# A change to a kernel

A Trainium2 kernel in raw Bass. Each change is traced through the code before it is run; then its result is given, and at the end why.

## The inputs

From the reference program:

~~~python
D_MODEL = 1024
BATCH = 1
SEQ = 512
DEPTH = 1
DEC_BATCH = 8
DEC_SEQ = 1
PAST_LEN = 4096
PAGE_SIZE = 128
HEAD_DIM = 64
N_HEADS_TOTAL = D_MODEL // HEAD_DIM
N_ATT_HEADS = N_HEADS_TOTAL // 2
N_RWKV_HEADS = N_HEADS_TOTAL - N_ATT_HEADS
ATT_WIDTH = N_ATT_HEADS * HEAD_DIM
RWKV_WIDTH = N_RWKV_HEADS * HEAD_DIM
DIL_PATTERNS = ((128, 1), (512, 4), (2048, 16))
MAX_WIN = max(w for w, _ in DIL_PATTERNS)
Q_BLOCK = 128
DECAY_LORA = max(32, int(round(1.8 * D_MODEL ** 0.5 / 32.0)) * 32)
AAA_LORA = max(32, int(round(1.8 * D_MODEL ** 0.5 / 32.0)) * 32)
GATE_LORA = max(32, int(round(0.6 * D_MODEL ** 0.8 / 32.0)) * 32)
D_FF = 256 * int(round(8 * D_MODEL / 3 / 256))
CONV_W = 3
LN_EPS = 1e-5
GN_EPS = 64e-5
ALPHA = (2.0 * DEPTH) ** 0.25
BETA = (8.0 * DEPTH) ** -0.25
RW_SPLITS = (RWKV_WIDTH, 2 * RWKV_WIDTH, 3 * RWKV_WIDTH, 3 * RWKV_WIDTH + DECAY_LORA, 3 * RWKV_WIDTH + DECAY_LORA + AAA_LORA)
IN_COLS = 3 * ATT_WIDTH + RW_COLS
~~~

The reference program's inputs, by name, type and shape:

~~~text
x_prompt: float32 [1, 512, 1024]
x_sample: float32 [8, 1, 1024]
cache_k_win: float32 [1, 8, 2048, 8, 64]
cache_v_win: float32 [1, 8, 2048, 8, 64]
state_shift: float32 [1, 8, 1024]
state_wkv: float32 [1, 8, 8, 64, 64]
state_conv: float32 [1, 8, 2, 2816]
w_in: float32 [1, 1024, 3360]
mu_shift: float32 [1, 1824]
w0: float32 [1, 512]
w_lora_up: float32 [1, 64, 512]
a0: float32 [1, 512]
a_lora_up: float32 [1, 64, 512]
g_lora_up: float32 [1, 160, 512]
k_k: float32 [1, 512]
k_a: float32 [1, 512]
r_k: float32 [1, 8, 64]
gn_w: float32 [1, 512]
gn_b: float32 [1, 512]
w_out: float32 [1, 1024, 1024]
ln1_g: float32 [1, 1024]
ln1_b: float32 [1, 1024]
w_ffn_in: float32 [1, 1024, 5632]
conv_w: float32 [1, 3, 2816]
conv_b: float32 [1, 2816]
w_ffn_out: float32 [1, 2816, 1024]
ln2_g: float32 [1, 1024]
ln2_b: float32 [1, 1024]
~~~

## The kernel

This version passes the check below. Parts that the changes do not touch are left out, as marked.

~~~python
import math
from contextlib import ExitStack
import numpy as np
import concourse.bass as bass
from concourse import mybir
F32 = mybir.dt.float32
F32R = mybir.dt.float32r
ALU = mybir.AluOpType
ACT = mybir.ActivationFunctionType
AX = mybir.AxisListType.X
P = 128
D = 1024
T = 512
B = 8
HD = 64
H = 8
AW = H * HD
# ... lines 18 to 22 left out
TB = T // P
CC = AW // P
XC = T + 2 * B
# ... lines 26 to 45 left out
J_V, J_K, J_KK, J_R = (3 + i * CC for i in range(4))
N_RW = N_IN - N_ATT
# ... lines 48 to 62 left out
NKV = 3
# ... lines 64 to 69 left out
CH = 64
NCH = T // CH
NLEV = 6
# ... lines 73 to 88 left out
def place(j):
    kind = (j - 3) // CC
    return j if j < 3 else (J_R, J_K, J_V)[kind] + (j - 3) % CC
def shape_constants():
    i = np.arange(P)
    c = {}
    c["ident"] = np.eye(P, dtype=np.float32)
    c["head_sum"] = (i[:, None] // HD == i[None, :] // HD).astype(np.float32)
    c["centre"] = c["ident"] - c["head_sum"] / HD
    c["ones32"] = np.ones((P, 32), np.float32)
    c["hsel"] = (np.arange(32)[None, :] == i[:, None] // HD).astype(np.float32) / HD
    g4 = np.arange(4)
    c["gsel"] = (i[:, None, None] == 32 * g4[None, :, None] + i[None, None, :] // HD).astype(np.float32)
    c["lsel"] = np.tile((i[:, None, None] == 32 * g4[None, :, None]).astype(np.float32), (1, 1, P))
    k, t = i % CH, np.arange(CH)
    lev = np.zeros((P, NLEV + 1, CH), np.float32)
    for l in range(NLEV):
        row, at = k[:, None] >> l, t[None, :] >> l
        if l == 0:
            row, at = at, row
        lev[:, l] = (row % 2 == 1) & (at == row - 1)
# ... lines 110 to 116 stand in the diff
    c["abias"] = np.where(n > 0, np.log(np.maximum(n, 1)) - slope[:, None, None] * dist, NEG).astype(np.float32)
    far = np.full((NSB, P), -1)
    far[0] = P - i
    far[1, :96] = 512 - 4 * i[:96]
    far[1, 96] = 0
    far[2, :96] = 2048 - 16 * i[:96]
    m = (far <= 128) * 1 + ((far % 4 == 0) & (far <= 512)) * 1 + (far % 16 == 0) * 1
    sb = np.where(far >= 0, np.log(np.maximum(m, 1)) - slope[:, None, None] * far, NEG)
    c["sbias"] = np.tile(sb.reshape(H, NSB * P), (B, 1)).astype(np.float32)
    r = i - 40 * (i // 32)
    c["own_head"] = ((r[:, None] == np.arange(AW)[None, :] // HD) & (r[:, None] < H)).astype(np.float32)
    row = np.arange(32)
    c["ksel"] = (row[None, None, :] == 2 * np.arange(CC)[None, :, None] + (i // HD)[:, None, None]).astype(np.float32)
    c["bsel"] = ((i % 32)[:, None, None] == 2 * np.arange(CC)[None, :, None] + (i // HD)[None, None, :])\
        .astype(np.float32).reshape(P, AW)
    c["quad"] = (i[:, None] // 32 == np.arange(4)).astype(np.float32)
    return c
def layer(nc, a):
    perm = ExitStack()
    def sem(name):
        return perm.enter_context(nc.semaphore(name))
    def sb(stack, name, shape, dt=F32):
        return stack.enter_context(nc.sbuf_tensor(name, shape, dt))
    def gap(stack, name, floats):
        sb(stack, "gap_" + name, [P, floats])
    banks = perm.enter_context(nc.psum_tensor("banks", [P, 8, 512], F32))
# ... lines 143 to 170 left out
    level = sb(mixer, "level", [P, NLEV + 1, CH])
    causal = sb(mixer, "causal", [P, 4 * CH])
    rw = sb(mixer, "rw", [P, N_RW + CC, XC])
# ... lines 174 to 176 left out
    aa = sb(mixer, "aa", [P, CC, XC])
    carry = sb(mixer, "carry", [P, (NCH + 1) * CC * HD])
    cum = carry[:, 0:CC * NCH * (CH + 1)].rearrange("p (c n t) -> p c n t", c=CC, n=NCH)
    st = carry[:, :].rearrange("p (n k) -> p n k", n=NCH + 1)
    refs = sb(mixer, "refs", [P, CC, NCH])
    dec = sb(mixer, "dec", [P, CC, NCH])
# ... lines 183 to 203 left out
    pb2 = ExitStack()
# ... lines 205 to 210 left out
    kv = sb(pb2, "kv", [P, NKV * NSB * AW])
    vt = sb(pb2, "vt", [P, TB, AW])
# ... lines 213 to 215 left out
    qs = sb(pb2, "qs", [P, 2, AW])
    srow = sb(pb2, "srow", [P, 3 * AW])
    sown = srow[:, 0:2 * AW].rearrange("p (g n) -> p g n", g=2)
    sscore = sb(pb2, "sscore", [P, NSB, B * H])
    sprob = sb(pb2, "sprob", [P, NSB, B * H])
    ssoft = qs[0:B * H, 0, 0:NSB * P]
# ... lines 222 to 231 stand in the diff
    nwu = sb(pb2, "nwu", [P, H, 2 * HD])
    mt = sb(pb2, "mt", [P, 2, CC * HD])
    nv = sb(pb2, "nv", [P, 2, CC * HD])
    snew = sb(pb2, "snew", [P, CC * HD])
    gate_up = sb(pb2, "gate_up", [P, 2, AW])
    gsel = sb(pb2, "gsel", [P, 4, P])
    gsq = sb(pb2, "gsq", [P, AW])
    gyc = sb(pb2, "gyc", [P, AW])
    gsb = sb(pb2, "gsb", [P, AW])
    yrow = sb(pb2, "yrow", [B, AW])
    pb2.close()
# ... lines 243 to 246 left out
    gap(pc, "tail", (NLEV + 1) * CH + 4 * CH + P - 34 * FT)
# ... lines 248 to 277 left out
    kv_landed = [sem(f"kv_landed{i}") for i in range(NKV)]
# ... lines 279 to 340 left out
    bo_done = sem("bo_done")
# ... lines 342 to 351 left out
    y_rows_ps = sem("y_rows_ps")
    y_dec = sem("y_dec")
    vt_ps = sem("vt_ps")
    vt_done = sem("vt_done")
    bt_ps = sem("bt_ps")
# ... lines 357 to 362 stand in the diff
    p_ps = sem("p_ps")
    p_done = sem("p_done")
    d_ps = sem("d_ps")
    d_done = sem("d_done")
    b1_ps = sem("b1_ps")
    b1_done = sem("b1_done")
    wu_ps = sem("wu_ps")
    wu_done = sem("wu_done")
# ... lines 371 to 373 left out
    nv_done = sem("nv_done")
    y0_done = sem("y0_done")
    ch_ps = sem("ch_ps")
    st_done = sem("st_done")
    yi_ps = sem("yi_ps")
    yi_done = sem("yi_done")
# ... lines 380 to 419 left out
        def own(signal):
            count[signal.name] = count.get(signal.name, 0) + 1
            engine.wait_ge(signal, count[signal.name])
# ... lines 423 to 429 left out
        return buf[:, 0:CC * w].rearrange("p (c t) -> p c t", c=CC)
    def unit_of(x, u):
        return x[:, :, u * P:(u + 1) * P] if u < TB else x[:, :, T + 1:XC:2]
    def mixed(x, u):
# ... lines 434 to 439 stand in the diff
            n = KT if s < N_IN else k_tiles(s - N_IN)
            if s >= 2:
                sp.wait_ge(w_hi_ready, s - 1)
                if s - 2 < N_IN:
# ... lines 444 to 447 left out
        def bias(h):
            if h >= 2:
                sp.wait_ge(a_biased, H * (h // 2))
            sp.dma_start(abias[:, h % 2, :], a["abias"][h]).then_inc(b_landed[h % 2], 16)
        def keys_of(b):
            r = b % NKV
            if b >= NKV:
                sp.wait_ge(s_red, b - NKV + 1)
# ... lines 456 to 461 left out
        def query(b):
            if b >= 2:
                sp.wait_ge(s_prod, b - 1)
            sp.dma_start(qs[:, b % 2, :], a["q_rows"][b:b + 1, :].broadcast_to([P, AW])).then_inc(q_landed[b % 2], 16)
# ... lines 466 to 560 left out
        sp.wait_ge(st_done, NCH)
        sp.dma_start(a["wkv_out"], st[:, NCH, :]).then_inc(outs, 16)
# ... lines 563 to 576 left out
    def _(pool):
        own = settled(pool)
# ... lines 579 to 590 left out
        def products(b):
            r = b % NKV
            pool.wait_ge(kv_landed[r], 64 * (b // NKV + 1))
# ... lines 594 to 617 left out
        def gate_parts(u):
# ... lines 619 to 624 left out
            pool.tensor_tensor(unit(gw_gate[:, u % 2, 0, :], u), unit(gsb, u),
                               par[:, C_GW:C_GW + CC].unsqueeze(2).broadcast_to([P, CC, w]), ALU.mult).then_inc(gn_g, 1)
# ... lines 627 to 630 left out
        def odd_low(half, i):
# ... lines 632 to 634 left out
            pool.tensor_tensor(x1_lo[:, x, span(half)], z[:, x, span(half)], x1_hi[:, x, span(half)].bitcast(F32),
                               ALU.subtract).then_inc(ln_lo_odd, 1)
# ... lines 637 to 656 left out
    def _(ac):
        own = settled(ac)
        def w_high(s):
# ... lines 660 to 662 left out
            ac.activation(w_hi[:, s % 2, :], w_raw[:, s % 2, :], ACT.Copy).then_inc(w_hi_ready, 1)
            own(w_hi_ready)
        def late_high(l):
# ... lines 666 to 677 left out
            ac.activation(w_at(l)[0][:, 0:n * P], w_raw[:, s % 2, 0:n * P], ACT.Copy).then_inc(w_hi_ready, 1)
# ... lines 679 to 682 left out
        for k in range(KT):
            ac.wait_ge(x_landed[k], 16)
            ac.activation(x_hi[:, k, :], att[:, k, :], ACT.Copy).then_inc(x_hi_ready, 1)
            own(x_hi_ready)
        def evac(s, half):
# ... lines 688 to 704 left out
            ac.activation(out, banks[:, (2 * s + half) % 3, 0:XH], ACT.Copy).then_inc(in_copied, 1)
# ... lines 706 to 718 left out
        def pt_copy(u):
# ... lines 720 to 724 left out
            ac.activation(pt[:, u % 2, 0:n], banks[:, 4 - u % 2, 0:n], ACT.Copy).then_inc(a_pt, 1)
            own(a_pt)
        def att_mix(c):
            ac.wait_ge(a_pv, TB * (c + 1))
            ac.activation(mixa_hi[:, c, 0:T], banks[:, 5, :], ACT.Copy).then_inc(a_mix_hi, 1)
# ... lines 730 to 736 left out
        def key_square(c):
# ... lines 738 to 740 left out
            ac.activation(ksq[:, c % 2, :], rw[:, J_KK + c, :], ACT.Square).then_inc(n_sq, 1)
            own(n_sq)
        def decays(c):
# ... lines 744 to 748 left out
            for i, sign in enumerate((-DEC, DEC)):
                ac.activation(edec[:, i, :, :], cum[:, c, :, :], ACT.Exp, scale=sign).then_inc(edec_done, 1)
                own(edec_done)
        for s in range(N_IN + 1):
# ... lines 753 to 756 left out
            if s == 1:
                ac.wait_ge(rw_ready, 1)
                ac.activation(rw[0:64, J_WA, :], rw[0:64, J_WA, :], ACT.Tanh).then_inc(lo_act, 1)
# ... lines 760 to 785 left out
        def rows_copy(i):
            ac.wait_ge(s_rows_ps, i + 1)
            ac.activation(srow[0:B, i * AW:(i + 1) * AW], banks[0:B, 7, :], ACT.Copy).then_inc(s_rows, 1)
            own(s_rows)
        def vt_copy(tb):
            ac.wait_ge(vt_ps, tb + 1)
            ac.activation(vt[:, tb, :], banks[:, 6, :], ACT.Copy).then_inc(vt_done, 1)
            own(vt_done)
        def x0_copy(n):
# ... lines 795 to 801 stand in the diff
            ac.activation(rhs2[:, :, HD:2 * HD], banks[:, 2, :].rearrange("p (h v) -> p h v", h=H), ACT.Copy)\
                .then_inc(b1_done, 1)
            own(b1_done)
        def wu_copy(n):
            for g, b in enumerate((3, 6)):
                ac.wait_ge(wu_ps, 2 * n + g + 1)
                ac.activation(nwu[:, 4 * g:4 * g + 4, :], banks[:, b, :].rearrange("p (h v) -> p h v", h=4),
                              ACT.Copy, scale=-1.0).then_inc(wu_done, 1)
                own(wu_done)
# ... lines 811 to 817 stand in the diff
                ac.activation(yy[:, :, q * CH:(q + 1) * CH],
                              banks[:, b, 256:512].rearrange("p (c t) -> p c t", c=CC), ACT.Copy)\
                    .then_inc(y0_done, 1)
                own(y0_done)
        def token_copy(n):
            for i in range(3):
                ac.wait_ge(bt_ps, 3 * n + i + 1)
                if i < 2:
                    ac.activation((atok if i == 0 else ktok)[:, :], banks[:, 6, :], ACT.Copy).then_inc(bt_done, 1)
                else:
                    ac.activation(rhs2[:, :, 0:HD], banks[:, 6, :].rearrange("p (h k) -> p h k", h=H), ACT.Copy)\
                        .then_inc(bt_done, 1)
                own(bt_done)
        ac.wait_ge(ga_done, 1)
        ac.activation(gath[:, :, 1, :], gath[:, :, 1, :], ACT.Exp, scale=-DEC).then_inc(ga_exp, 1)
        own(ga_exp)
        ac.wait_ge(ends_in, 2 * CC)
        ac.activation(dec[:, :, :], dec[:, :, :], ACT.Exp, scale=DEC).then_inc(ends_done, 1)
# ... lines 836 to 843 left out
        ac.activation(sixr[:, :], banks[0:6 * B, 7, :], ACT.Copy).then_inc(ga_row, 1)
# ... lines 845 to 847 left out
        for c in range(CC):
            ac.wait_ge(bo_done, c + 1)
            ac.activation(rw[:, J_V + c, :], rw[:, J_V + c, :], ACT.Identity, bias=col(C_GB + c)).then_inc(vb_done, 1)
            own(vb_done)
        ac.wait_ge(att_left, 16)
# ... lines 853 to 864 stand in the diff
                    own(s_prob)
                if n == TB - 1:
                    ac.activation(rw[:, J_G:J_G + 2, :], rw[:, J_G:J_G + 2, :], ACT.Sigmoid).then_inc(lo_act, 1)
                    own(lo_act)
# ... lines 869 to 872 left out
        def gate_copy(u):
# ... lines 874 to 877 left out
            ac.activation(gsb[:, 0:w], banks[:, 5, 0:w], ACT.Copy).then_inc(gn_gs, 1)
# ... lines 879 to 893 left out
        def gn_high(u):
            ac.wait_ge(gn_o, u + 1)
            ac.activation(mixed(mixb_hi, u), unit(gyc, u), ACT.Copy).then_inc(gn_hi, 1)
# ... lines 897 to 944 left out
        def ln_root(half):
            ac.wait_ge(n_sum, SQ_L + KT // 2 * (half + 1))
            ac.activation(lst[:, 1, :], banks[:, (3, 7)[half], Q:2 * Q], ACT.Sqrt,
                          bias=col(C_EPS), scale=1.0 / D).then_inc(n_root, 1)
# ... lines 949 to 967 left out
        for f in range(FT):
# ... lines 969 to 986 left out
            ac.activation(h_hi[:, f, :], hh[:, :], ACT.Copy).then_inc(h_hi_ready, 1)
# ... lines 988 to 1019 left out
    def _(ve):
        own = settled(ve)
        chain = [0]
        def link(ins):
            chain[0] += 1
            ins.then_inc(dve, 1)
            ve.wait_ge(dve, chain[0])
        def tt(out, a0, a1, op):
            return ve.tensor_tensor(out, a0, a1, op)
        def stt(out, a0, s, a1, op0, op1):
            return ve.scalar_tensor_tensor(out, a0, s, a1, op0, op1)
        def w_low(s):
            ve.wait_ge(w_hi_ready, s + 1)
            tt(w_lo[:, s % 2, :], w_raw[:, s % 2, :], w_hi[:, s % 2, :].bitcast(F32), ALU.subtract).then_inc(w_lo_ready, 1)
            own(w_lo_ready)
        w_low(0)
        for k in range(KT):
            ve.wait_ge(x_hi_ready, k + 1)
            tt(x_lo[:, k, :], att[:, k, :], x_hi[:, k, :].bitcast(F32), ALU.subtract).then_inc(x_lo_ready, 1)
# ... lines 1039 to 1044 left out
        def shift(s):
# ... lines 1046 to 1051 left out
            stt(out, out, col(C_MU + j), cur, ALU.mult, ALU.add).then_inc(rw_ready, 1)
            own(rw_ready)
        def soft(u):
# ... lines 1055 to 1061 left out
            stt(x, banks[:, 6 + u % 2, 0:n], HD ** -0.5, abias[:, h % 2, T - n:T], ALU.mult, ALU.add).then_inc(a_biased, 1)
# ... lines 1063 to 1065 left out
        def scale(u):
# ... lines 1067 to 1071 left out
        def mix_lo(c):
            ve.wait_ge(a_mix_hi, c + 1)
            tt(mixa_lo[:, c, 0:T], banks[:, 5, :], mixa_hi[:, c, 0:T].bitcast(F32), ALU.subtract).then_inc(a_mix_lo, 1)
            own(a_mix_lo)
        def key_in(c):
            ve.tensor_scalar(rw[:, J_KK + c, :], rw[:, J_K + c, :], col(C_KK + c), None, ALU.mult).then_inc(kk_in, 1)
            own(kk_in)
        def decay_sums(c):
# ... lines 1080 to 1085 left out
            tt(x, x, refs[:, c, :].unsqueeze(2).broadcast_to([P, NCH, CH + 1]), ALU.subtract).then_inc(ends_in, 1)
            own(ends_in)
            link(tt(dec[:, c, 0:NCH - 1], cum[:, c, 1:NCH, 0], cum[:, c, 0:NCH - 1, CH], ALU.subtract))
            ve.tensor_scalar(dec[:, c, NCH - 1:NCH], cum[:, c, NCH - 1:NCH, CH], -1.0, None, ALU.mult).then_inc(ends_in, 1)
            own(ends_in)
        def key_norm(c):
# ... lines 1092 to 1095 left out
            tt(kk2, kk2, banks[:, b:b + 2, 0:XH], ALU.mult).then_inc(kk_ap, 1)
# ... lines 1097 to 1100 left out
        def transform(c):
            link(stt(yy[:, c, :], rw[:, J_R + c, :], col(C_RK + c), rw[:, J_K + c, :], ALU.mult, ALU.mult))
            ve.wait_ge(edec_done, 2 * c + 2)
            for x, e in ((rw[:, J_KK + c, 0:T], edec[:, 0, :, 0:CH]), (rw[:, J_R + c, 0:T], edec[:, 0, :, 1:CH + 1]),
                         (aa[:, c, 0:T], edec[:, 1, :, 1:CH + 1]), (rw[:, J_K + c, 0:T], edec[:, 1, :, 1:CH + 1])):
                x = x.rearrange("p (n t) -> p n t", t=CH)
                tt(x, x, e, ALU.mult).then_inc(qb_done, 1)
                own(qb_done)
        for s in range(N_IN + 1):
# ... lines 1110 to 1119 left out
            if s == 7:
# ... lines 1121 to 1124 left out
                link(ve.reciprocal(knorm[:, :], knorm[:, :]))
                tt(kbig[:, :].rearrange("p (g t) -> p g t", g=4), knorm[:, :].unsqueeze(1).broadcast_to([P, 4, SUM]),
                   par[:, C_QUAD:C_QUAD + 4].unsqueeze(2).broadcast_to([P, 4, SUM]), ALU.mult).then_inc(n_inv, 1)
# ... lines 1128 to 1135 left out
            if 0 <= k < TICKS:
                for p in range(2):
                    soft(2 * k + p)
                for p in range(2):
                    scale(2 * k + p)
            if s in S_SHAPE:
                transform(S_SHAPE.index(s))
        for q, src in ((0, rw[:, J_R:J_R + CC]), (2, rw[:, J_K:J_K + CC]), (3, rw[:, J_V:J_V + CC]),
                       (4, rw[:, J_KK:J_KK + CC]), (5, aa)):
# ... lines 1145 to 1183 stand in the diff
                q = 2 * n + j
                tt(mt[:, j, :].rearrange("p (c k) -> p c k", c=CC),
                   banks[:, b, 0:256].rearrange("p (c k) -> p c k", c=CC),
                   eye.unsqueeze(1).broadcast_to([P, CC, CH]), ALU.add).then_inc(mr_done, 1)
                own(mr_done)
                r = rw[:, J_R:J_R + CC, q * CH:(q + 1) * CH]
                tt(r, r, banks[:, b, 256:512].rearrange("p (c t) -> p c t", c=CC), ALU.add).then_inc(mr_done, 1)
# ... lines 1191 to 1203 stand in the diff
            ve.wait_ge(y0_done, 2 * n + 2)
            skip = CH if n == 0 else 0
            y = yy[:, :, n * P + skip:n * P + P]
            tt(y, y, banks[:, 2, :].rearrange("p (c t) -> p c t", c=CC)[:, :, skip:P], ALU.add).then_inc(yi_done, 1)
            own(yi_done)
        def bonus(c):
            ve.wait_ge(bo_ps, c + 1)
            ve.wait_ge(vt_done, TB)
            v = rw[:, J_V + c, :].rearrange("p (a b) -> p a b", a=2)
            tt(v, banks[:, 2:4, 0:XH], v, ALU.mult).then_inc(bo_done, 1)
            own(bo_done)
        def s_score(b):
            r = b % NKV
            ve.wait_ge(s_prod, b + 1)
            ve.tensor_reduce(sscore[:, :, b * H:(b + 1) * H],
                             kv[:, r * NSB * AW:(r + 1) * NSB * AW].rearrange("p (t h d) -> p t h d", t=NSB, d=HD),
                             AX, ALU.add).then_inc(s_red, 1)
            own(s_red)
        def s_shifted():
            ve.wait_ge(s_st, 1)
            ve.wait_ge(late_landed, 32)
            link(stt(ssoft, banks[0:B * H, 7, 0:NSB * P], HD ** -0.5, sbias[:, :], ALU.mult, ALU.add))
            ve.tensor_reduce(sstat[:, 0:1], ssoft, AX, ALU.max, negate=True).then_inc(s_max, 1)
            own(s_max)
        def s_scaled():
            ve.wait_ge(s_exp, 1)
            link(ve.reciprocal(sstat[:, 2:3], sstat[:, 1:2]))
            ve.tensor_scalar(ssoft, ssoft, sstat[:, 2:3], None, ALU.mult).then_inc(s_prn, 1)
            own(s_prn)
        def own_heads(g):
            ve.wait_ge(own_landed, 16)
            ve.wait_ge(s_pv, NSB * (g + 1))
            tt(sown[:, g, :], banks[:, 7, :], low_up[:, :], ALU.mult).then_inc(s_own, 1)
            own(s_own)
        def state_sum(i):
            if i == 0:
                ve.wait_ge(sw_a, 1)
            else:
                ve.wait_ge(sw_a, 7)
            ve.tensor_reduce(ssa[:, i, :], swt[:, :, :], AX, ALU.add).then_inc(sw_y if i else sw_sa, 1)
            own(sw_y if i else sw_sa)
# ... lines 1245 to 1282 stand in the diff
                .then_inc(z_ready, 1)
            own(z_ready)
        def rwkv_sum(half, m):
            ve.wait_ge(o_ps, (Z_A, Z_B)[half] + m + 1)
            tt(z[:, m, span(half)], z[:, m, span(half)], banks[:, 2 * (m % 2), 0:TH], ALU.add).then_inc(z_ready, 1)
            own(z_ready)
        def gn_gted(u):
            ve.wait_ge(n_sq, SQ_G + u + 1)
            ve.wait_ge(gn_g, 2 * u + 1)
            tt(unit(gyc, u), unit(banks[:, 4, :], u), unit(gw_gate[:, u % 2, 0, :], u), ALU.mult).then_inc(gn_ya, 1)
# ... lines 1293 to 1300 left out
        def gn_out(u):
# ... lines 1302 to 1304 left out
            tt(unit(gyc, u), unit(gyc, u), unit(gw_gate[:, u % 2, 1, :], u), ALU.add).then_inc(gn_o, 1)
            own(gn_o)
        def gn_low(u):
            ve.wait_ge(gn_hi, u + 1)
            tt(mixed(mixb_lo, u), unit(gyc, u), mixed(mixb_hi, u).bitcast(F32), ALU.subtract).then_inc(gn_lo, 1)
# ... lines 1310 to 1314 left out
        tt(mixa_lo[:, :, T:TC], banks[:, 7, 0:CC * B].rearrange("p (c b) -> p c b", c=CC),
           mixa_hi[:, :, T:TC].bitcast(F32), ALU.subtract).then_inc(s_mix_lo, 1)
# ... lines 1317 to 1370 left out
        def ln_centre(half, i):
            ve.wait_ge(ln_mb, half + 1)
            x = z[:, 2 * i:2 * i + 2, span(half)]
            tt(x, x, across(1), ALU.subtract).then_inc(ln_c, 1)
# ... lines 1375 to 1421 left out
        for f in range(FT):
# ... lines 1423 to 1435 left out
            stt(cv[:, 0:n], g[:, 0:n], col(C_CW + f), cv[:, 0:n], ALU.mult, ALU.add).then_inc(cv_ready, 1)
# ... lines 1437 to 1443 left out
            tt(h_lo[:, f, :], hh[:, :], h_hi[:, f, :].bitcast(F32), ALU.subtract).then_inc(h_lo_ready, 1)
            own(h_lo_ready)
        def down_sum(m):
# ... lines 1447 to 1449 left out
            stt(z2, z2, ALPHA, banks[:, b:b + 2, 0:TH], ALU.mult, ALU.add).then_inc(z_ready, 1)
# ... lines 1451 to 1459 left out
        for c in range(KT - 1):
            x = z[:, c, :].rearrange("p (a b) -> p a b", a=2)
            tt(x, x, shift2, ALU.subtract).then_inc(ln_c, 1)
            own(ln_c)
        x = z[:, KT - 1, :].rearrange("p (a b) -> p a b", a=2)
        stt(x, x, ALPHA, shift2, ALU.mult, ALU.subtract).then_inc(ln_c, 1)
        own(ln_c)
        def l2_last(half):
            ve.wait_ge(late_used, (2 * FT + len(DOWN) * (KT - 1)) + half + 1)
            tt(z[:, KT - 1, span(half)], z[:, KT - 1, span(half)], banks[:, 2 + half, 0:TH], ALU.add)                .then_inc(z_ready, 1)
# ... lines 1470 to 1512 left out
    def _(pe):
        def mm(out, l, r, start=True, stop=True):
            return pe.matmul(out, l, r, start=start, stop=stop)
# ... lines 1516 to 1628 left out
        def vt_rows(tb):
            if tb == 0:
                pe.wait_ge(rw_ready, N_RW)
            else:
                pe.wait_ge(vt_done, tb)
            for c in range(CC):
                ins = pe.transpose(banks[:, 6, c * P:(c + 1) * P], rw[:, J_V + c, tb * P:tb * P + P], ident[:, :])
            ins.then_inc(vt_ps, 1)
        def gathered():
            pe.wait_ge(ga_done, 6)
            pe.wait_ge(ga_exp, 1)
            pe.wait_ge(s_rows, 3)
            for c in range(CC):
                ins = pe.transpose(banks[0:6 * B, 7, c * P:(c + 1) * P], gath[:, c, :, :].rearrange("p q b -> p (q b)"),
                                   ident[:, :])
            ins.then_inc(ga_ps, 1)
        def bonus(c):
            if c == 0:
                pe.wait_ge(late_landed, 32)
                pe.wait_ge(sc_done, 4)
            else:
                pe.wait_ge(bo_done, c)
# ... lines 1651 to 1653 left out
        def decode_scores():
            pe.wait_ge(s_red, B)
            pe.wait_ge(ga_row, 1)
            for t in range(NSB):
                ins = pe.transpose(banks[0:B * H, 7, t * P:(t + 1) * P], sscore[:, t, :], ident[:, :])
            ins.then_inc(s_st, 1)
# ... lines 1660 to 1665 left out
        def decode_values(v):
            g, t = divmod(v, NSB)
            landed = (4, 8, 16)[v // 2] if v % 2 == 0 else (8, 12, 16)[v // 2]
            pe.wait_ge(s_prob, 1)
            pe.wait_ge(vs_landed[v % 2], 16 * landed)
            if v == NSB:
                pe.wait_ge(s_own, 1)
            for j in range(4):
                ins = mm(banks[32 * j:32 * j + 32, 7, :], sprob[:, t, 32 * g:32 * g + 32],
                         kv[:, (v % 2) * 4 * AW + j * AW:(v % 2) * 4 * AW + (j + 1) * AW], t == 0, t == NSB - 1)
            ins.then_inc(s_pv, 1)
        def decode_sums():
            pe.wait_ge(s_own, 2)
            for g in range(2):
                for c in range(CC):
                    ins = mm(banks[:, 7, c * B + 4 * g:c * B + 4 * g + 4], sown[:, g, c * P:(c + 1) * P],
                             par[:, C_QUAD:C_QUAD + 4])
            ins.then_inc(s_sum, 1)
        def head(h):
# ... lines 1685 to 1717 stand in the diff
                if l == 1:
                    pe.wait_ge(x0_done, 2 * n + g + 1)
                else:
                    pe.wait_ge(d_done, k - 1)
# ... lines 1722 to 1780 stand in the diff
            pe.wait_ge(mr_done, 4 * (q // 2) + 4)
            for c in range(CC):
                for p in range(2):
                    ins = mm(banks[rows(p), 3, c * HD:(c + 1) * HD], mt[rows(p), q % 2, c * HD:(c + 1) * HD],
                             st[rows(p), q, c * HD:(c + 1) * HD])
            ins.then_inc(ch_ps, 1)
        def state_outputs(n):
            pe.wait_ge(mr_done, 4 * n + 4)
            pe.wait_ge(y0_done, 2 * n + 2)
            pe.wait_ge(st_done, 2 * n + 1)
            for j in range(2):
# ... lines 1792 to 1794 left out
                for c in range(CC):
                    for p in range(2):
                        ins = mm(banks[rows(p), 2, c * P + j * CH:c * P + (j + 1) * CH], st[rows(p), q, c * HD:(c + 1) * HD],
                                 rw[rows(p), J_R + c, q * CH:(q + 1) * CH])
            ins.then_inc(yi_ps, 1)
        def to_tokens(n, i):
            if i >= 1:
                pe.wait_ge(bt_done, 3 * n + i)
            elif n == 0:
                pe.wait_ge(vt_done, TB)
            else:
                pe.wait_ge(y0_done, 2 * n - 1)
            x = (aa[:, 0:CC, :], rw[:, J_K:J_K + CC, :], rw[:, J_KK:J_KK + CC, :])[i]
            for c in range(CC):
                ins = pe.transpose(banks[:, 6, c * P:(c + 1) * P], x[:, c, n * P:n * P + P], ident[:, :])
            ins.then_inc(bt_ps, 1)
        pe.wait_ge(in_copied, 2 * N_IN)
        pe.wait_ge(a_biased, UNITS)
# ... lines 1813 to 1862 stand in the diff
        def parts(out, l, c0, count, hi, lo, cols, first, last, beside=None):
            wh, wl = w_at(l)
            for k in range(count):
                c = slice((c0 + k) * P, (c0 + k + 1) * P)
                xh, xl = hi(k)[:, cols], lo(k)[:, cols]
                mm(out, wh[:, c], xh, first and k == 0, False)
                mm(out, wh[:, c], xl, False, False)
                ins = mm(out, wl[:, c], xh, False, last and k == count - 1)
# ... lines 1871 to 1892 left out
        def gate(u):
# ... lines 1894 to 1900 left out
            tok = slice(u * P, (u + 1) * P) if u < TB else slice(T + 1, XC, 2)
# ... lines 1902 to 1906 left out
        def gn_centre(u):
            if u < TB:
                pe.wait_ge(yi_done, u + 1)
# ... lines 1910 to 1913 left out
            mm(unit(banks[:, 4, :], u), centre[:, :], unit_of(yy, u)).then_inc(gn_c, 1)
# ... lines 1915 to 1984 left out
        def ln_sum(half, c):
            pe.wait_ge(z_ready, (Z_A, Z_B)[half] + c + 1)
            if (half, c) == (0, 0):
                pe.wait_ge(st_done, NCH)
# ... lines 1989 to 2161 left out
def kernel(**inputs):
# ... lines 2163 to 2180 left out
    rows = [mu_tiles] + [w[n].reshape(-1, P) for n in
                         ("w0", "a0", "k_k", "k_a", "r_k", "gn_w", "gn_b", "ln1_g", "ln1_b", "ln2_g", "ln2_b",
                          "conv_w", "conv_b")]
# ... lines 2184 to 2215 left out
    new = slice(T + 1, XC, 2)
# ... lines 2217 to 2223 left out
~~~

## The check

Each version is built for the chip and then run in the instruction-level simulator with its race detector on. The run must end, and the outputs must be finite and agree with the reference within bounds. A version can fail by a data race, a semaphore race, a deadlock, NaN or inf, wrong values, a read of memory that it has not written, or a refusal by the build. The simulator fills memory that was never written with NaN and refuses most reads of bytes that still belong to an earlier tile.

## Change 1, to the kernel above

~~~diff
--- before.py
+++ after.py
@@ -110,7 +110,7 @@
     lev[:, NLEV] = k[:, None] == t[None, :]
     c["level"] = lev
     before, upto = k[:, None] < t[None, :], k[:, None] <= t[None, :]
-    c["causal"] = np.concatenate([before, upto, before, upto], 1).astype(np.float32)
+    c["causal"] = np.concatenate([before, upto, before, lev[:, 0]], 1).astype(np.float32)
     dist = (T - P) + i[:, None] - np.arange(T)[None, :]
     n = (dist >= 0) * ((dist <= 128) * 1 + (dist % 4 == 0) * 1 + (dist % 16 == 0) * 1)
     slope = 2.0 ** -np.arange(1, H + 1)
@@ -222,10 +222,10 @@
     sbias = sb(pb2, "sbias", [B * H, NSB * P])
     sstat = sb(pb2, "sstat", [B * H, 4])
     head_sum = sb(pb2, "head_sum", [P, P])
-    ms = sb(pb2, "ms", [P, 2, H, 4 * CH])
+    ms = sb(pb2, "ms", [P, 2, H, 3 * CH])
+    lower = sb(pb2, "lower", [P, H, 2, CH])
     xx = sb(pb2, "xx", [P, H, 2, CH])
     xf = sb(pb2, "xf", [P, H, CH])
-    pm = sb(pb2, "pm", [P, H, CH])
     rhs2 = sb(pb2, "rhs2", [P, H, 2 * HD])
     atok = sb(pb2, "atok", [P, AW])
     ktok = sb(pb2, "ktok", [P, AW])
@@ -357,6 +357,7 @@
     bt_done = sem("bt_done")
     sc_ps = sem("sc_ps")
     sc_done = sem("sc_done")
+    pc_ps = sem("pc_ps")
     xt_done = sem("xt_done")
     x0_ps = sem("x0_ps")
     x0_done = sem("x0_done")
@@ -434,6 +435,10 @@
         return x[:, :, u * P:(u + 1) * P] if u < TB else x[:, :, T:TC]
     def span(half):
         return slice(half * TH, (half + 1) * TH)
+    def post_bank(n, p):
+        return 2 + p if n == 0 else (3, 6)[p]
+    def value_bank(n, p):
+        return 2 + p if n == 0 else (2, 6)[p]
     @block.sync
     def _(sp):
         def weights(s):
@@ -795,7 +800,7 @@
             for g in range(2):
                 ac.wait_ge(x0_ps, 2 * n + g + 1)
                 ac.activation(xx[:, 4 * g:4 * g + 4, 0, :],
-                              banks[:, 4 + g, 0:256].rearrange("p (h s) -> p h s", h=4), ACT.Copy).then_inc(x0_done, 1)
+                              banks[:, 4 * g, 0:256].rearrange("p (h s) -> p h s", h=4), ACT.Copy).then_inc(x0_done, 1)
                 own(x0_done)
         def b1_copy(n):
             ac.wait_ge(b1_ps, n + 1)
@@ -811,7 +816,10 @@
         def ny_copy(n):
             ac.wait_ge(ny_ps, n + 1)
             for j, b in enumerate((6, 2)):
-                ac.activation(nv[:, j, :], banks[:, b, 0:256], ACT.Copy).then_inc(nv_done, 1)
+                for c in range(CC):
+                    x = slice(c * HD, (c + 1) * HD)
+                    ins = ac.activation(nv[:, j, x], banks[:, b, x], ACT.Copy, scale=dec[:, c, 2 * n + j:2 * n + j + 1])
+                ins.then_inc(nv_done, 1)
                 own(nv_done)
             for j, b in enumerate((6, 2)):
                 q = 2 * n + j
@@ -853,12 +861,11 @@
         for n in range(TB):
             if n >= 1:
                 b1_copy(n - 1)
+                wu_copy(n - 1)
                 if n == 2:
                     ac.wait_ge(s_max, 1)
                     ac.activation(ssoft, ssoft, ACT.Exp, bias=sstat[:, 0:1], accum_out=sstat[:, 1:2]).then_inc(s_exp, 1)
                     own(s_exp)
-                wu_copy(n - 1)
-                if n == 2:
                     ac.wait_ge(s_pback, 1)
                     ac.activation(sprob[:, :, :], banks[:, 7, 0:NSB * B * H].rearrange("p (t n) -> p t n", t=NSB),
                                   ACT.Copy).then_inc(s_prob, 1)
@@ -1145,39 +1152,46 @@
             ve.tensor_copy(gath[:, :, q, :], src[:, :, T + 1:XC:2]).then_inc(ga_done, 1)
             own(ga_done)
         eye = level[:, NLEV, :]
-        def masked(n, g):
+        def inverse_start(n, g):
             ve.wait_ge(sc_ps, 2 * n + g + 1)
-            for p in range(2):
-                tt(ms[:, n % 2, 4 * g + p:4 * g + 4:2, :],
-                   banks[:, 2 * g + p, :].rearrange("p (c s) -> p c s", c=2),
-                   causal[:, :].unsqueeze(1).broadcast_to([P, 2, 4 * CH]), ALU.mult).then_inc(sc_done, 1)
-                own(sc_done)
             hs = slice(4 * g, 4 * g + 4)
-            link(tt(pm[:, hs, :], ms[:, n % 2, hs, 0:CH], level[:, 0, :].unsqueeze(1).broadcast_to([P, 4, CH]),
-                    ALU.mult))
-            tt(xx[:, hs, 1, :], eye.unsqueeze(1).broadcast_to([P, 4, CH]), pm[:, hs, :], ALU.subtract)\
+            link(tt(lower[:, hs, :, :].rearrange("p (c b) a s -> p b c (a s)", b=2),
+                    banks[:, 4 * g:4 * g + 2, 0:256].rearrange("p b (c s) -> p b c s", c=2),
+                    causal[:, 2 * CH:4 * CH].unsqueeze(1).unsqueeze(1).broadcast_to([P, 2, 2, 2 * CH]), ALU.mult))
+            tt(xx[:, hs, 1, :], eye.unsqueeze(1).broadcast_to([P, 4, CH]), lower[:, hs, 1, :], ALU.subtract)\
                 .then_inc(xt_done, 1)
             own(xt_done)
+        def key_masks(n):
+            ve.wait_ge(pc_ps, 3 * n + 1)
+            for p in range(2):
+                tt(ms[:, n % 2, p::2, CH:3 * CH], banks[:, post_bank(n, p), :].rearrange("p (c s) -> p c s", c=CC),
+                   causal[:, 0:2 * CH].unsqueeze(1).broadcast_to([P, CC, 2 * CH]), ALU.mult).then_inc(sc_done, 1)
+                own(sc_done)
+        def value_mask(n, p):
+            ve.wait_ge(pc_ps, 3 * n + p + 2)
+            tt(ms[:, n % 2, p::2, 0:CH], banks[:, value_bank(n, p), 0:256].rearrange("p (c s) -> p c s", c=CC),
+               causal[:, CH:2 * CH].unsqueeze(1).broadcast_to([P, CC, CH]), ALU.mult).then_inc(sc_done, 1)
+            own(sc_done)
         def halves(n, l):
             for g in range(2):
                 k = (NLEV - 1) * 2 * n + 2 * (l - 1) + g
                 hs = slice(4 * g, 4 * g + 4)
                 ve.wait_ge(p_ps, k + 1)
-                tt(pm[:, hs, :], banks[:, 4 + g, 0:256].rearrange("p (h s) -> p h s", h=4),
+                tt(lower[:, hs, 1, :], banks[:, 4 * g, 0:256].rearrange("p (h s) -> p h s", h=4),
                    level[:, l, :].unsqueeze(1).broadcast_to([P, 4, CH]), ALU.mult).then_inc(p_done, 1)
                 own(p_done)
-        def updates(n, l):
-            for g in range(2):
-                k = (NLEV - 1) * 2 * n + 2 * (l - 1) + g
-                hs = slice(4 * g, 4 * g + 4)
-                ve.wait_ge(d_ps, k + 1)
-                if l < NLEV - 1:
-                    x = xx[:, hs, :, :].rearrange("p h a s -> p (h a s)")
-                    tt(x, x, banks[:, g, :], ALU.subtract).then_inc(d_done, 1)
-                else:
-                    tt(xf[:, hs, :], xx[:, hs, 1, :], banks[:, g, 0:256].rearrange("p (h s) -> p h s", h=4),
-                       ALU.subtract).then_inc(d_done, 1)
-                own(d_done)
+        def update(n, l, g):
+            k = (NLEV - 1) * 2 * n + 2 * (l - 1) + g
+            hs = slice(4 * g, 4 * g + 4)
+            ve.wait_ge(d_ps, k + 1)
+            if l < NLEV - 1:
+                x = xx[:, hs, :, :].rearrange("p h a s -> p a h s")
+                tt(x, x, banks[:, 4 * g:4 * g + 2, 256:512].rearrange("p a (h s) -> p a h s", h=4), ALU.subtract)\
+                    .then_inc(d_done, 1)
+            else:
+                tt(xf[:, hs, :], xx[:, hs, 1, :], banks[:, 4 * g + 1, 256:512].rearrange("p (h s) -> p h s", h=4),
+                   ALU.subtract).then_inc(d_done, 1)
+            own(d_done)
         def transitions(n):
             ve.wait_ge(mr_ps, n + 1)
             for j, b in enumerate((2, 3)):
@@ -1191,13 +1205,14 @@
                 own(mr_done)
         def chain_state(q):
             ve.wait_ge(nv_done, q + 1)
-            new = nv[:, q % 2, :]
-            if q >= 1:
+            if q == 0:
+                ins = ve.tensor_copy(st[:, 1, :], nv[:, 0, :])
+            else:
                 ve.wait_ge(ch_ps, q)
-                link(tt(snew[:, :], nv[:, q % 2, :], banks[:, 3, 0:256], ALU.add))
-                new = snew[:, :]
-            tt(st[:, q + 1, :].rearrange("p (c v) -> p c v", c=CC), new.rearrange("p (c v) -> p c v", c=CC),
-               dec[:, :, q].unsqueeze(2).broadcast_to([P, CC, HD]), ALU.mult).then_inc(st_done, 1)
+                for c in range(CC):
+                    x = slice(c * HD, (c + 1) * HD)
+                    ins = stt(st[:, q + 1, x], banks[:, 3, x], dec[:, c, q:q + 1], nv[:, q % 2, x], ALU.mult, ALU.add)
+            ins.then_inc(st_done, 1)
             own(st_done)
         def add_y(n):
             ve.wait_ge(yi_ps, n + 1)
@@ -1245,38 +1260,48 @@
         ve.wait_ge(slot_used, N_IN)
         ve.wait_ge(a_mix_hi, CC)
         ve.wait_ge(ends_done, 1)
-        masked(0, 0)
-        masked(0, 1)
+        inverse_start(0, 0)
+        inverse_start(0, 1)
+        key_masks(0)
         for n in range(TB):
             for l in range(1, NLEV):
                 halves(n, l)
-                if n == 0 and l >= 3:
-                    s_score(l - 3)
+                if n == 0 and l == 1:
+                    value_mask(0, 0)
+                    value_mask(0, 1)
+                if n >= 1 and l == 1:
+                    key_masks(n)
+                if n >= 1 and l in (2, 3):
+                    value_mask(n, l - 2)
+                if n == 0 and l >= 4:
+                    s_score(l - 4)
                 if n == 1:
-                    s_score(l + 2)
+                    s_score(l + 1)
                 if (n, l) == (2, 1):
+                    s_score(B - 1)
+                if (n, l) == (2, 2):
                     s_shifted()
-                if (n, l) == (2, 2):
+                    state_sum(0)
+                if (n, l) == (2, 3):
                     s_scaled()
-                if (n, l) == (2, 3):
-                    state_sum(0)
                 if (n, l) == (3, 2):
+                    state_sum(1)
+                if (n, l) == (3, 3):
                     own_heads(0)
-                if (n, l) == (3, 1):
-                    state_sum(1)
                 if l == 5 and n >= 1:
-                    chain_state(2 * n - 2)
-                updates(n, l)
+                    chain_state(2 * n - 1)
+                for g in range(2):
+                    update(n, l, g)
+                    if l == 5 and n + 1 < TB:
+                        inverse_start(n + 1, g)
                 if n == 0 and l >= 2:
                     bonus(l - 2)
                 if l == 3 and n >= 1:
                     transitions(n - 1)
+                if l == 4 and n >= 1:
+                    chain_state(2 * n - 2)
             if n >= 1:
-                chain_state(2 * n - 1)
                 add_y(n - 1)
-            if n + 1 < TB:
-                masked(n + 1, 0)
-                masked(n + 1, 1)
         def attn_sum(m, half):
             ve.wait_ge(o_ps, 2 * m + half + 1)
             stt(z[:, m, span(half)], z[:, m, span(half)], ALPHA, banks[:, half, 0:TH], ALU.mult, ALU.add)\
@@ -1685,33 +1710,52 @@
             return 64 * (h % 2), h // 2, slice(h * HD, (h + 1) * HD)
         def rows(j):
             return slice(CH * j, CH * j + CH)
-        def chunk_scores(n, g):
+        def inverse_scores(n, g):
             if n == 0:
                 pe.wait_ge(qb_done, 4 * CC)
-            if n >= 1:
-                pe.wait_ge(d_done, 2 * (NLEV - 1) * n)
-            if n >= 1 and g == 1:
-                pe.wait_ge(bo_done, CC)
-            if g == 1 and n >= 2:
-                pe.wait_ge(st_done, 2 * n - 2)
-                pe.wait_ge(yi_done, n - 1)
-            for c in (2 * g, 2 * g + 1):
-                for i, x in enumerate((aa[:, c, :], rw[:, J_K + c, :])):
+            else:
+                pe.wait_ge(p_done, 2 * (NLEV - 1) * n - 1 + g)
+            for i in range(2):
+                c = 2 * g + i
+                for a in range(2):
                     for j in range(2):
                         tok = slice((2 * n + j) * CH, (2 * n + j + 1) * CH)
                         for p in range(2):
-                            o = banks[rows(j), 2 * g + p, 256 * (c % 2) + 2 * CH * i:256 * (c % 2) + 2 * CH * (i + 1)]
-                            ins = mm(o.rearrange("p (a t) -> p a t", a=2), x[rows(p), tok],
-                                     rw[rows(p), J_KK + c:J_R + c + 1:CC, tok])
+                            ins = mm(banks[rows(j ^ 1 ^ a), 4 * g + p, (2 * i + a) * CH:(2 * i + a + 1) * CH],
+                                     aa[rows(p), c, tok], rw[rows(p), J_KK + c, tok])
             ins.then_inc(sc_ps, 1)
-        def start_inverse(n):
-            for g in range(2):
-                pe.wait_ge(xt_done, 2 * n + g + 1)
-                for i in range(4):
-                    for j in range(2):
-                        ins = mm(banks[rows(j), 4 + g, i * CH:(i + 1) * CH], xx[rows(j), 4 * g + i, 1, :],
-                                 level[rows(j), NLEV, :])
-                ins.then_inc(x0_ps, 1)
+        def key_scores(n):
+            if n >= 1:
+                pe.wait_ge(st_done, 2 * n - 2)
+                pe.wait_ge(bt_done, 3 * n)
+            for c in range(CC):
+                for j in range(2):
+                    tok = slice((2 * n + j) * CH, (2 * n + j + 1) * CH)
+                    for p in range(2):
+                        o = banks[rows(j), post_bank(n, p), 2 * CH * c:2 * CH * (c + 1)]
+                        ins = mm(o.rearrange("p (a t) -> p a t", a=2), rw[rows(p), J_K + c, tok],
+                                 rw[rows(p), J_KK + c:J_R + c + 1:CC, tok])
+            ins.then_inc(pc_ps, 1)
+        def value_scores(n, p):
+            if n == 0:
+                pe.wait_ge(sc_done, 2)
+            elif p == 0:
+                pe.wait_ge(b1_done, n)
+            else:
+                pe.wait_ge(wu_done, 2 * n)
+            for c in range(CC):
+                for j in range(2):
+                    tok = slice((2 * n + j) * CH, (2 * n + j + 1) * CH)
+                    ins = mm(banks[rows(j), value_bank(n, p), c * CH:(c + 1) * CH], aa[rows(p), c, tok],
+                             rw[rows(p), J_R + c, tok])
+            ins.then_inc(pc_ps, 1)
+        def start_inverse(n, g):
+            pe.wait_ge(xt_done, 2 * n + g + 1)
+            for i in range(4):
+                for j in range(2):
+                    ins = mm(banks[rows(1 - j), 4 * g, i * CH:(i + 1) * CH], xx[rows(j), 4 * g + i, 1, :],
+                             level[rows(j), NLEV, :])
+            ins.then_inc(x0_ps, 1)
         def half_products(n, l):
             for g in range(2):
                 k = (NLEV - 1) * 2 * n + 2 * (l - 1) + g
@@ -1722,59 +1766,73 @@
                 for i in range(4):
                     h = 4 * g + i
                     for j in range(2):
-                        ins = mm(banks[rows(j), 4 + g, i * CH:(i + 1) * CH], ms[rows(j), n % 2, h, 0:CH],
-                                 xx[rows(j), h, 0, :])
+                        ins = mm(banks[rows(j), 4 * g, i * CH:(i + 1) * CH], lower[rows(1 - j), h, 0, :],
+                                 xx[rows(1 - j), h, 0, :])
                 ins.then_inc(p_ps, 1)
-        def full_products(n, l):
-            for g in range(2):
-                k = (NLEV - 1) * 2 * n + 2 * (l - 1) + g
-                pe.wait_ge(p_done, k + 1)
-                for i in range(4):
-                    h = 4 * g + i
-                    for j in range(2):
-                        if l == NLEV - 1:
-                            ins = mm(banks[rows(j), g, i * CH:(i + 1) * CH], pm[rows(j), h, :], xx[rows(j), h, 1, :])
-                        else:
-                            o = banks[rows(j), g, 2 * i * CH:2 * (i + 1) * CH]
-                            mm(o[:, 0:CH], xx[rows(j), h, 1, :], pm[rows(j), h, :])
-                            ins = mm(o[:, CH:2 * CH], pm[rows(j), h, :], xx[rows(j), h, 1, :])
-                ins.then_inc(d_ps, 1)
+        def full_products(n, l, g):
+            k = (NLEV - 1) * 2 * n + 2 * (l - 1) + g
+            pe.wait_ge(p_done, k + 1)
+            if l == NLEV - 1 and n + 1 < TB:
+                pe.wait_ge(sc_ps, 2 * n + g + 3)
+            for i in range(4):
+                h = 4 * g + i
+                o = slice(256 + i * CH, 256 + (i + 1) * CH)
+                for j in range(2):
+                    ins = mm(banks[rows(j), 4 * g + 1, o], lower[rows(j), h, 1, :], xx[rows(j), h, 1, :])
+                    if l < NLEV - 1:
+                        ins = mm(banks[rows(1 - j), 4 * g, o], xx[rows(j), h, 1, :], lower[rows(j), h, 1, :])
+            ins.then_inc(d_ps, 1)
         def value_side(n):
             pe.wait_ge(sc_done, 4 * n + 4)
+            if n >= 1:
+                pe.wait_ge(yi_done, n)
             for h in range(H):
                 for j in range(2):
-                    ins = mm(banks[rows(j), 2, h * HD:(h + 1) * HD], ms[rows(j), n % 2, h, 2 * CH:3 * CH],
+                    ins = mm(banks[rows(j), 2, h * HD:(h + 1) * HD], ms[rows(j), n % 2, h, CH:2 * CH],
                              vt[rows(j), n, h * HD:(h + 1) * HD])
             ins.then_inc(b1_ps, 1)
         def solved(n):
             pe.wait_ge(b1_done, n + 1)
             pe.wait_ge(bt_done, 3 * n + 3)
             pe.wait_ge(d_done, 2 * (NLEV - 1) * (n + 1))
+            pe.wait_ge(st_done, 2 * n)
+            pe.wait_ge(sc_done, min(4 * n + 6, 4 * TB))
             for g in range(2):
                 for i in range(4):
                     for j in range(2):
                         ins = mm(banks[rows(j), (3, 6)[g], i * P:(i + 1) * P], xf[rows(j), 4 * g + i, :],
                                  rhs2[rows(j), 4 * g + i, :])
                 ins.then_inc(wu_ps, 1)
-        def heads_by_chunk():
-            return [(c, j, p, 2 * c + p) for c in range(CC) for j in range(2) for p in range(2)]
         def step_terms(n):
             pe.wait_ge(wu_done, 2 * n + 2)
-            for c, j, p, h in heads_by_chunk():
-                w = nwu[rows(j), h, 0:HD]
-                mm(banks[rows(p), 2 + j, c * HD:(c + 1) * HD], w, atok[rows(j), h * HD:(h + 1) * HD])
-                ins = mm(banks[rows(p), 2 + j, 256 + c * CH:256 + (c + 1) * CH], w, ms[rows(j), n % 2, h, CH:2 * CH])
+            pe.wait_ge(sc_done, min(4 * n + 7, 4 * TB))
+            for c in range(CC):
+                for a in range(2):
+                    for j in range(2):
+                        for p in range(2):
+                            h = 2 * c + p
+                            x = ms[rows(j), n % 2, h, 0:CH] if a else atok[rows(j), h * HD:(h + 1) * HD]
+                            ins = mm(banks[rows(p), 2 + j, 256 * a + c * CH:256 * a + (c + 1) * CH],
+                                     nwu[rows(j), h, 0:HD], x)
             ins.then_inc(mr_ps, 1)
         def value_terms(n):
             pe.wait_ge(mr_done, 4 * n + 2)
-            for c, j, p, h in heads_by_chunk():
-                u, v = nwu[rows(j), h, HD:2 * HD], vt[rows(j), n, h * HD:(h + 1) * HD]
-                o = banks[rows(p), (6, 2)[j], c * HD:(c + 1) * HD]
-                mm(o, atok[rows(j), h * HD:(h + 1) * HD], u, True, False)
-                mm(o, ktok[rows(j), h * HD:(h + 1) * HD], v, False, True)
-                o = banks[rows(p), (6, 2)[j], 256 + c * CH:256 + (c + 1) * CH]
-                mm(o, u, ms[rows(j), n % 2, h, CH:2 * CH], True, False)
-                ins = mm(o, v, ms[rows(j), n % 2, h, 3 * CH:4 * CH], False, True)
+            pe.wait_ge(sc_done, min(4 * n + 8, 4 * TB))
+            for c in range(CC):
+                for a in range(4):
+                    for j in range(2):
+                        for p in range(2):
+                            h = 2 * c + p
+                            u, v = nwu[rows(j), h, HD:2 * HD], vt[rows(j), n, h * HD:(h + 1) * HD]
+                            o = banks[rows(p), (6, 2)[j], 256 * (a // 2) + c * CH:256 * (a // 2) + (c + 1) * CH]
+                            if a == 0:
+                                mm(o, atok[rows(j), h * HD:(h + 1) * HD], u, True, False)
+                            elif a == 1:
+                                mm(o, ktok[rows(j), h * HD:(h + 1) * HD], v, False, True)
+                            elif a == 2:
+                                mm(o, u, ms[rows(j), n % 2, h, 0:CH], True, False)
+                            else:
+                                ins = mm(o, v, ms[rows(j), n % 2, h, 2 * CH:3 * CH], False, True)
             ins.then_inc(ny_ps, 1)
         def chain_step(q):
             pe.wait_ge(st_done, q)
@@ -1813,50 +1871,62 @@
         pe.wait_ge(a_pt, UNITS)
         pe.wait_ge(a_mix_hi, CC)
         pe.wait_ge(a_mix_lo, CC)
+        inverse_scores(0, 0)
+        inverse_scores(0, 1)
+        key_scores(0)
         token_rows(0)
-        chunk_scores(0, 0)
+        start_inverse(0, 0)
         token_rows(1)
-        chunk_scores(0, 1)
+        start_inverse(0, 1)
+        vt_rows(0)
         token_rows(2)
-        vt_rows(0)
-        start_inverse(0)
-        gathered()
         vt_rows(1)
         for n in range(TB):
             for l in range(1, NLEV):
                 half_products(n, l)
-                if n >= 1 and l <= 4:
-                    (value_side, solved, step_terms, value_terms)[l - 1](n - 1)
-                if n >= 2 and l == 5:
-                    chain_step(2 * n - 2)
-                if (n, l) in ((0, 1), (0, 2)):
-                    vt_rows(1 + l)
-                if (n, l) == (2, 3):
+                if n >= 1 and l <= 3:
+                    (value_side, solved, step_terms)[l - 1](n - 1)
+                if n >= 1 and l == 1:
+                    key_scores(n)
+                if n >= 1 and l in (2, 3):
+                    value_scores(n, l - 2)
+                if (n, l) == (2, 4):
                     decode_back()
-                if (n, l) in ((2, 4), (2, 5)):
-                    decode_values(l - 4)
-                if n == 3 and l != 2:
-                    decode_values((2, 0, 3, 4, 5)[l - 1])
-                if n >= 1 and l == NLEV - 1:
-                    to_tokens(n, 0)
-                full_products(n, l)
+                if n >= 1 and l == 4:
+                    if n >= 2:
+                        chain_step(2 * n - 2)
+                    value_terms(n - 1)
+                if (n, l) == (0, 1):
+                    value_scores(0, 0)
+                    value_scores(0, 1)
+                    gathered()
+                if (n, l) in ((0, 2), (0, 3)):
+                    vt_rows(l)
+                if (n, l) == (2, 5):
+                    decode_values(0)
+                if n == 3 and l != 3:
+                    decode_values((1, 2, 0, 3, 4)[l - 1])
+                for g in range(2):
+                    if l == NLEV - 1 and n + 1 < TB:
+                        inverse_scores(n + 1, g)
+                    if l == NLEV - 1 and g == 0 and n >= 1:
+                        chain_step(2 * n - 1)
+                    if l == NLEV - 1 and g == 1:
+                        to_tokens(n, 0)
+                    full_products(n, l, g)
                 if n == 0 and l >= 2:
                     bonus(l - 2)
-                if l == NLEV - 1:
-                    if n == 0:
-                        to_tokens(n, 0)
-                    to_tokens(n, 1)
-            if n == 1:
-                decode_scores()
+                if (n, l) == (2, 1):
+                    decode_scores()
+            to_tokens(n, 1)
             if n >= 1:
-                chain_step(2 * n - 1)
                 state_outputs(n - 1)
             if n + 1 < TB:
-                chunk_scores(n + 1, 0)
-                chunk_scores(n + 1, 1)
+                start_inverse(n + 1, 0)
             to_tokens(n, 2)
             if n + 1 < TB:
-                start_inverse(n + 1)
+                start_inverse(n + 1, 1)
+        decode_values(NKV + 2)
         pe.wait_ge(d_done, 2 * (NLEV - 1) * TB)
         pe.wait_ge(st_done, NCH - 2)
         pe.wait_ge(yi_done, TB - 1)
~~~

### Trace

1. Hunks in order.
- causal: the fourth block becomes `lev[:, 0]`.
- SBUF: `ms` shrinks to 3*CH, `lower` is new, `pm` goes.
- New semaphore `pc_ps`; new `post_bank` and `value_bank`.
- ACT: `x0_copy` reads bank 4g; `ny_copy` scales `nv` by `dec`; `wu_copy` moves ahead of the `s_exp` block.
- DVE: `masked` splits into `inverse_start`, `key_masks`, `value_mask`; `halves`, `update` and `chain_state` change, and the loop is rescheduled.
- PE: `chunk_scores` splits into `inverse_scores`, `key_scores`, `value_scores`; the products use banks 0, 1 (g=0) and 4, 5 (g=1); step and value terms are reordered, waits are added, and the loop is rescheduled.

2. Values of the inverse. `inverse_scores` writes bank 4g+p, columns (2i+a)*64, rows j^1^a. So a=0 is chunk j on swapped rows and a=1 is on its own rows. `inverse_start` views `lower` heads as (c b), with b=p and c=i, masked by `before` for a=0 and level 0 for a=1. Level 0 has odd t and k=t-1, a subset of `before`, so `lower[...,1]` equals the old `pm`. `start_inverse` writes rows 1-j, so `xx[...,0]` is swapped too. `half_products` reads rows 1-j of `lower[...,0]` and `xx[...,0]` and writes rows j. `full_products` puts the plain product in bank 4g+1 on rows j and the transposed one in bank 4g on rows 1-j, and `update` maps bank to a. This is consistent.

3. Values elsewhere. The new `ms` blocks are aa·R (upto), K·KK (before), K·R (upto). `value_side` takes CH:2CH, `step_terms` 0:CH, `value_terms` 0:CH with u and 2CH:3CH with v. These are the old blocks 2, 1, 1, 3. State: old (nv+bank)*dec, new bank*dec + nv*dec with q=2n+j. Equal; q=0 copies the scaled `nv`. `scale=dec[:, c, q]` is a [P,1] operand, which the Trainium skill's ScalarE page allows. The `stt` has one PSUM tensor input.

4. Accumulation in `value_terms`: does a start clear an open group? For each bank (6,2)[j] and rows(p) the order is a=0 start, a=1 add, a=2 start, a=3 add, so groups close before the next start. Bank j receives only row tile j.

5. Banks 0, 1, 4, 5 in the loop. `half_products` at l>1 waits d_done k-1, which covers the update of k-2 (same g), so upper columns are already read. `full_products` waits p_done k+1, so the DVE read of bank 4g is over. At l=5, `inverse_scores(n+1,g)` waits p_done 10(n+1)-1+g: for n=0, 9 then 10, i.e. halves(0,5,g) done. Bank 4g+1 was read by update l=4, already awaited. `full_products` then waits sc_ps 2n+g+3, serializing row tiles in bank 4g+1. `inverse_start(n+1,g)` follows `update(n,5,g)` and its d_ps wait, so `lower` and `xx[...,1]` are no longer read. `start_inverse` waits xt_done, after the DVE read of bank 4g.

6. Row tiles. Within inverse scores, bank 4g+p holds only row tile p. In half, full and start products two row tiles write one bank, but in different quadrants. The Trainium skill's PSUM page reports row-tile errors for one bank × quadrant. In bank 4g quadrant rows(j) always comes from row tile 1-j, except in the scores, fenced as above.

7. Banks 2, 3, 6, middle trip n=2. `key_scores(2)` uses 3 and 6: st_done 2 covers chain_state(1), whose ch_ps 1 covers chain_step(1); bt_done 6 covers the last copy of bank 6. `value_side(1)` on bank 2 waits yi_done 1. `solved(1)` on 3 and 6 waits sc_done 10, both key masks of n=2. `value_scores(2,0)` on bank 2 waits b1_done 2. `step_terms(1)` on 2 and 3 waits wu_done 4 and sc_done 11, the bank 2 mask. `value_scores(2,1)` on bank 6 waits wu_done 4. `value_terms(1)` on 6 and 2 waits mr_done 6 (bank 2 adds) and sc_done 12. `to_tokens(2,0)` waits y0_done 3, the bank 6 copy of n=1. Every reader is fenced; at n=3 the min caps at 16.

8. Removed wait `bo_done, CC`. DVE bonus(3) reads banks 2 and 3 after inverse_start(1,1), so xt_done does not cover it, yet `value_side(0)` writes bank 2 in trip 1. It follows half_products(1,1), which waits x0_done 3 and 4, from ACT's x0_copy(1). ACT's printed loop over `bo_done, c + 1` precedes its trips. x0_copy(1)'s call line is left out; it must come before b1_copy(0) in trip 1. If it lies in trip 0, as expected, bo_done 4 is observed. No printed line shows a conflict.

9. Does moving `gathered` behind half_products(0,1) deadlock? half_products waits x0_done, and ACT's sixr copy needs `gathered`. If x0_copy(0) followed sixr, ACT and PE would wait on each other. The call's place (836–843 or 845–847) is left out. The old PE issued start_inverse(0) ahead of gathered, which fits x0_copy(0) ahead of sixr. vt_rows(1) needs only vt_done 1, and vt_rows(2) comes after gathered.

10. Other waits by trip. s_score: n=0 gives 0, 1; n=1 gives 2 to 6; (2,1) gives 7, then decode_scores (s_red 8) follows full_products(2,1). s_shifted at (2,2) feeds s_exp, placed after wu_copy(1), whose solved(1) is at (2,2). s_scaled at (2,3), decode_back at (2,4), then value_terms(1). decode_values: 0 at (2,5), 1, 2 at (3,1), (3,2); own_heads(0) at (3,3) needs s_pv 3; value 3 at (3,4) needs s_own 1; 5 after the loop. chain_step: 1 in trip 1, then 2, 3 and 4, 5; chain_state waits ch_ps q in matching order. chain_state(2n-1) precedes update(n,5) on DVE, while chain_step(2n-1) precedes full_products(n,5,0) on PE, so there is no cycle. st_done reaches 6 before the tail.

11. Buffers. `ms[n%2]` is rewritten in trip n; value_terms(n-2) ended in trip n-1 by nv_done. `nv` is rewritten after value_terms(n) waits on mr_done, later on DVE than chain_state(2n-1). Four `nv` writes carry one increment on the last; ScalarE and VectorE queues are strict FIFO, and no piece reads another's output.

12. Space: ms -1024 floats, lower +1024, pm -512. `xx` and `xf` keep their addresses; `rhs2` through `yrow` drop by 2 KiB. Later tensors reuse this region after `pb2.close()`; their layout is left out, so an overlap with an early load there is an open risk, not a shown fault.

13. Weighing: no printed line fails. The riskiest new access is the score write of n+1 beside the last products of n in one bank, closed by `pe.wait_ge(sc_ps, 2 * n + g + 3)` and the p_done wait. What remains rests on unseen ACT call order and the later SBUF layout. The forecast is a pass, with a race as the main alternative.

Verdict before the run: it passes the check (chance of passing: 76 in 100).

### Result

The version passed the check.

## Why change 1 passed

A near version failed with a data race:

~~~text
PsumBankConflict: PSUM bank conflict (core 0): PE WRITE(banks) and the earlier PE WRITE(banks) both use PSUM bank 1, partitions 0-31, and nothing orders them: the earlier instruction is PE instruction #1888 and engine PE is only synchronized with PE instructions through #1862. PSUM collision: two Tensor Engine matmuls from different row tiles (stationary operands at SBUF partitions 64 and 0, tiling mode 64x64) write the same PSUM bank quadrant (partitions 0-63 and 0-63) without ordering. The PE array runs different row tiles of one tiling mode concurrently; on trn2 this is NRT error 1004 (PSUM_COLLISION) at 4 or more fp32 columns per matmul and silently wrong sums at 1-2 columns.
[cut]
~~~

From that version to this one:

~~~diff
--- before.py
+++ after.py
@@ -1773,4 +1773,6 @@
             k = (NLEV - 1) * 2 * n + 2 * (l - 1) + g
             pe.wait_ge(p_done, k + 1)
+            if l == NLEV - 1 and n + 1 < TB:
+                pe.wait_ge(sc_ps, 2 * n + g + 3)
             for i in range(4):
                 h = 4 * g + i
@@ -1905,11 +1907,11 @@
                 if n == 3 and l != 3:
                     decode_values((1, 2, 0, 3, 4)[l - 1])
-                if l == NLEV - 1:
-                    if n >= 1:
-                        chain_step(2 * n - 1)
-                    to_tokens(n, 0)
                 for g in range(2):
                     if l == NLEV - 1 and n + 1 < TB:
                         inverse_scores(n + 1, g)
+                    if l == NLEV - 1 and g == 0 and n >= 1:
+                        chain_step(2 * n - 1)
+                    if l == NLEV - 1 and g == 1:
+                        to_tokens(n, 0)
                     full_products(n, l, g)
                 if n == 0 and l >= 2:
~~~

The easiest place to break is bank 4g+1 at the last level. `inverse_scores(n + 1, g)` fills its columns 0–255 from `aa[rows(p), c, tok]`; there p=1, so the stationary operand starts at partition 64 and both 64-partition halves are written. `full_products(n, NLEV - 1, g)` comes later on PE and writes columns 256–511 of that bank, with j=0 from row tile 0 onto partitions 0–63.

The wait `pe.wait_ge(p_done, k + 1)` concerns a mask made from `half_products`, issued before those scores, so it does not order them. `pe.wait_ge(sc_ps, 2 * n + g + 3)` does: scores of n+1 raise `sc_ps` to exactly 2(n+1)+g+1.

The near version lacks that wait. Its message names bank 1, stationary operands at partitions 64 and 0, and unsynchronized PE writes; the pair is likely these scores and products at g=0, since the instructions are given only by number.

The deciding rule is in the message and the Trainium skill's PSUM page: different row tiles of one tiling mode may not write one bank × quadrant unordered, even at disjoint columns. Both give error 1004 at 4 or more columns. The chip itself was not run.

The trace in hindsight. Steps 5 and 6 decided it: step 5 named the `sc_ps` wait as "serializing row tiles in bank 4g+1", and step 6 gave the row-tile rule. Steps 8 and 9 rest on left-out ACT calls of `x0_copy` ("as expected"), and step 12 on an unseen later layout. The pass shows that this run had no deadlock through `gathered`, no reported race on banks 2 and 3, and no reported SBUF overlap.

To carry over. When a change packs matmuls from different row tiles of one tiling mode into separate columns of one PSUM bank, check that a wait or an explicit drain puts the later PE instruction behind the completion of the earlier one wherever they share a quadrant; an older DVE wait may not cover it.
